# A change to a kernel

A Trainium2 kernel in Tile. Each change is traced through the code before it is run; then its result is given, and at the end why.

## The inputs

From the reference program:

~~~python
D_MODEL = 1024
BATCH = 1
SEQ = 512
DEPTH = 1
D_MIX = 2 * D_MODEL
D_ML = D_MIX // 2
N_ML_HEADS = 4
ML_HEAD_DIM = D_ML // N_ML_HEADS
QK_CONV = 4
ML_CHUNK = 128
D_CV = D_MIX - D_ML
CV_KERNEL = 31
N_IN = 2 * D_ML + D_ML + D_ML + 2 * N_ML_HEADS + 2 * D_CV
D_FF = ((8 * D_MODEL // 3 + 127) // 128) * 128
FFN_KERNEL = 3
N_MOD = 6
EPS = 1e-6
kernel_name = "hymba_style_mlstm_conformer_convffn_block"
_drawn_inputs = setup_inputs
def setup_inputs(seed: int = 0) -> dict:
    key = jax.random.key(seed)
    ks = jax.random.split(key, 24)
    def nrm(k, shape, scale):
        return jax.random.normal(k, shape, jnp.float32) * scale
    def gain(k, shape):
        return 1.0 + nrm(k, shape, 0.05)
    Ly = DEPTH
    fbias = jnp.linspace(3.0, 6.0, N_ML_HEADS, dtype=jnp.float32)[None, :] + nrm(ks[9], (Ly, N_ML_HEADS), 0.1)
    return {
        "x": nrm(ks[0], (BATCH, SEQ, D_MODEL), 1.0),
        "c": nrm(ks[1], (BATCH, D_MODEL), 1.0),
        "ada_w": nrm(ks[2], (Ly, D_MODEL, N_MOD * D_MODEL), 0.5 * D_MODEL ** -0.5),
        "ada_b": nrm(ks[3], (Ly, N_MOD * D_MODEL), 0.02),
        "mix_pre_g": gain(ks[4], (Ly, D_MODEL)),
        "mix_post_g": gain(ks[5], (Ly, D_MODEL)),
        "w_in": nrm(ks[6], (Ly, D_MODEL, N_IN), D_MODEL ** -0.5),
        "qk_conv_w": nrm(ks[7], (Ly, QK_CONV, 2 * D_ML), QK_CONV ** -0.5),
        "qk_conv_b": nrm(ks[8], (Ly, 2 * D_ML), 0.02),
        "igate_b": nrm(ks[10], (Ly, N_ML_HEADS), 0.1),
        "fgate_b": fbias,
        "ml_norm_g": gain(ks[11], (Ly, D_ML)),
        "cv_dw_w": nrm(ks[12], (Ly, CV_KERNEL, D_CV), CV_KERNEL ** -0.5),
        "cv_dw_b": nrm(ks[13], (Ly, D_CV), 0.02),
        "cv_ln_g": gain(ks[14], (Ly, D_CV)),
        "cv_ln_b": nrm(ks[15], (Ly, D_CV), 0.02),
        "w_out": nrm(ks[16], (Ly, D_MIX, D_MODEL), D_MIX ** -0.5),
        "ffn_pre_g": gain(ks[17], (Ly, D_MODEL)),
        "ffn_post_g": gain(ks[18], (Ly, D_MODEL)),
        "ffn_up": nrm(ks[19], (Ly, D_MODEL, 2 * D_FF), D_MODEL ** -0.5),
        "ffn_conv_w": nrm(ks[20], (Ly, FFN_KERNEL, 2 * D_FF), FFN_KERNEL ** -0.5),
        "ffn_conv_b": nrm(ks[21], (Ly, 2 * D_FF), 0.02),
        "ffn_down": nrm(ks[22], (Ly, D_FF, D_MODEL), D_FF ** -0.5),
    }
def setup_inputs(seed=0):
    import zlib
    import numpy as np
    out = dict(_drawn_inputs(seed))
    spreads = {}
    factors = {'mix_pre_g': 3.764,
     'mix_post_g': 3.507,
     'qk_conv_b': 64.0,
     'igate_b': 200.0,
     'ml_norm_g': 5.96,
     'cv_dw_b': 6.54,
     'cv_ln_g': 4.35,
     'cv_ln_b': 22.314,
     'ffn_pre_g': 3.004,
     'ffn_post_g': 3.99,
     'ffn_conv_b': 7.391}
    for name, (base, spread) in spreads.items():
        noise = np.random.default_rng([zlib.crc32(name.encode()), seed]).standard_normal(out[name].shape)
        drawn = base * np.exp(spread * noise) if base else spread * noise
        out[name] = __import__('jax').numpy.asarray(drawn.astype(out[name].dtype))
    for name, factor in factors.items():
        out[name] = (out[name] * factor).astype(out[name].dtype)
    return out
~~~

## The kernel

This version passes the check below. Parts that the changes do not touch are left out, as marked.

~~~python
from contextlib import ExitStack, contextmanager
import numpy as np
import concourse.bass as bass
import concourse.tile as tile
from concourse import mybir
from concourse._compat import with_exitstack
from concourse.masks import make_identity
F32 = mybir.dt.float32
F32R = mybir.dt.float32r
BF16 = mybir.dt.bfloat16
AF = mybir.ActivationFunctionType
ALU = mybir.AluOpType
PSUM = bass.MemoryType.PSUM
P = 128
D = 1024
T = 512
KT = D // P
NT = T // P
H = 4
DH = 256
DFF = 2816
NF = DFF // P
CK = 31
LATER = 100000
EPS = 1e-6
SLOTS = 44
ADAS = 2
SIDE = 5
CVS = 4
WSLOTS = 20
RAWS = 2
# ... lines 32 to 38 stand in the diff
    VEC[_name] = (_n, _n + _w)
    _n += _w
NVEC = _n
MIX = [*range(6), *range(8, 14), 6, 7, 14, 15]
@with_exitstack
def decoder_layer(ctx, tc, w_glu0, x, xT, c, adaT, vecs, w_glu, w_qko, w_v0, w_v, w_out, w_up, w_down, out):
    nc = tc.nc
    V, S, G, PE = nc.vector, nc.scalar, nc.gpsimd, nc.tensor
    const = ctx.enter_context(tc.tile_pool(name="const", bufs=1))
    slots = ctx.enter_context(tc.tile_pool(name="slots", bufs=SLOTS))
    wpool = ctx.enter_context(tc.tile_pool(name="wpool", bufs=WSLOTS))
    raws = ctx.enter_context(tc.tile_pool(name="raws", bufs=RAWS))
    upool = ctx.enter_context(tc.tile_pool(name="upool", bufs=1))
    dram = ctx.enter_context(tc.tile_pool(name="dram", bufs=1, space=bass.MemoryType.DRAM))
    adas = ctx.enter_context(tc.tile_pool(name="adas", bufs=ADAS))
    vpool = ctx.enter_context(tc.tile_pool(name="vpool", bufs=2))
    cvs = ctx.enter_context(tc.tile_pool(name="cvs", bufs=CVS))
    small = ctx.enter_context(tc.tile_pool(name="small", bufs=6))
    psum = ctx.enter_context(tc.tile_pool(name="psum", bufs=1, space=PSUM))
    @contextmanager
    def in_order():
        traced = nc.cur_bb.bb.instructions
        first = traced[-1]
        yield
        a = next(i for i in reversed(range(len(traced))) if traced[i] is first) + 1
        last = {}
        for ins in traced[a:]:
            if ins.engine in (V.engine, S.engine, G.engine):
                if ins.engine in last:
                    tc.add_manual_dep(ins, last[ins.engine].name, mybir.DependencyInfo(mybir.DependencyClass.NoSync, mybir.DependencyReason.DATA),
                                      reason="program order")
                last[ins.engine] = ins
    @contextmanager
    def given_order(table, heads_of):
        traced = nc.cur_bb.bb.instructions
        first = traced[-1]
        yield
        a = next(i for i in reversed(range(len(traced))) if traced[i] is first) + 1
        for eng, text in table.items():
            mine = [ins for ins in traced[a:] if ins.engine == eng.engine]
            runs = [[int(z) for z in t.split("-")] for t in text.split()]
            order = [k for r in runs for k in range(r[0], r[-1] + 1)]
            assert sorted(order) == list(range(len(mine)))
            for k, n in zip(order, order[1:]):
                tc.add_manual_dep(mine[n], mine[k].name, mybir.DependencyInfo(mybir.DependencyClass.NoSync, mybir.DependencyReason.DATA),
                                  reason="written order")
            if eng in heads_of:
                ahead = next(ins for ins in reversed(traced[:a]) if ins.engine == eng.engine)
                tc.add_manual_dep(mine[order[heads_of[eng]]], ahead.name, mybir.DependencyInfo(mybir.DependencyClass.NoSync, mybir.DependencyReason.DATA),
                                  reason="written order")
    def slot(name, dt=F32):
        return slots.tile([P, T], dt, tag="t", name=name)
    def mmbank(name):
        return psum.tile([P, T], F32, tag="mm", bufs=4, name=name)
    def atbank(name):
        return psum.tile([P, T], F32, tag="at", bufs=2, name=name)
    cspool = tc.tile_pool(name="cspool", bufs=1, space=PSUM)
    cps = cspool.__enter__().tile([P, D], F32, name="cps")
    cvpool = []
    def cvbank(name):
        return cvpool[0].tile([P, T], F32, tag="cv", name=name)
    ident = const.tile([P, P], F32, name="ident")
    make_identity(nc, ident)
    ones = const.tile([P, P], F32, name="ones")
    V.memset(ones, 1.0)
    tri = const.tile([P, P], F32, name="tri")
    G.affine_select(out=tri, in_=ones, pattern=[[1, P]], compare_op=ALU.is_ge, fill=0.0, base=0, channel_multiplier=-1)
    cmask = const.tile([P, P], F32, name="cmask")
    V.memset(cmask, 0.0)
    G.affine_select(out=cmask, in_=cmask, pattern=[[1, P]], compare_op=ALU.is_ge, fill=1e30, base=0, channel_multiplier=-1)
    zero = const.tile([P, 1], F32, name="zero")
    V.memset(zero, 0.0)
    mhalf = const.tile([P, NT], F32, name="mhalf")
# ... lines 112 to 123 stand in the diff
    def vcols(name, i, n):
        a = VEC[name][0] + i
        return vec[:, a : a + n]
    for hf in range(2):
# ... lines 128 to 133 stand in the diff
        if i % 6 < 4 and 24 <= i < 40:
            r = spare[0][:, 2 * (i % 6) : 2 * (i % 6) + 2, :].rearrange("p j t -> p (j t)")
        else:
            r = adas.tile([P, D], F32, tag="ada", name=f"ada_{i}")
        nc.scalar.dma_start(r, adaT[i // 2][:, (i % 2) * D : (i % 2 + 1) * D])
        junk = small.tile([P, D], BF16, tag="junk", bufs=1, name=f"junk_{i}")
        t = V.scalar_tensor_tensor(out=junk, in0=r, scalar=1.0, in1=cb, op0=ALU.mult, op1=ALU.mult, accum_out=mod[:, i : i + 1])
        tc.add_manual_dep(t.ins, behind.ins.name, mybir.DependencyInfo(mybir.DependencyClass.NoSync, mybir.DependencyReason.DATA),
                          reason="order on VectorE")
    def ada_done(a, b):
        V.tensor_tensor(out=mod[:, a:b], in0=mod[:, a:b], in1=vcols("ada_b", a, b - a), op=ALU.add)
    def w_split(src, name, pool=None, tag="w", eng=None):
        n = src.shape[1]
        pool = pool or wpool
        hi = pool.tile([P, T], F32R, tag=tag, name=f"{name}h")
        lo = pool.tile([P, T], F32R, tag=tag, name=f"{name}l")
        S.activation(hi[:, :n], src, AF.Copy)
        (eng or G).tensor_tensor(out=lo[:, :n], in0=src, in1=hi[:, :n].bitcast(F32), op=ALU.subtract)
        return hi, lo
    def w_load(view, name, pool=None, tag="w"):
        n = view.shape[1]
        r = raws.tile([P, 2048], F32, tag="raw", name=name)
        nc.sync.dma_start(r[:, :n], view)
        return [w_split(r[:, a : min(a + T, n)], f"{name}_{a}", pool, tag) for a in range(0, n, T)]
    def blk(pieces, b):
        hi, lo = pieces[b // 4]
        a = (b % 4) * P
        return hi[:, a : a + P], lo[:, a : a + P]
    def mm3(ps, a, b, start, stop):
        PE.matmul(ps, a[0], b[0], start=start, stop=False)
        PE.matmul(ps, a[0], b[1], start=False, stop=False)
        PE.matmul(ps, a[1], b[0], start=False, stop=stop)
    def colsum(acc, n, name):
        ps = atbank(name)
        for i in range(n // P):
            PE.matmul(ps[:, i : i + 1], acc[:, i * P : (i + 1) * P], ones[:, :1], start=True, stop=True)
        return ps
    def bcast(col, n, name, bank=atbank):
        ps = bank(name)
        for i in range(n // P):
            PE.matmul(ps[:, i * P : (i + 1) * P], col[:, i : i + 1].to_broadcast([P, P]), ident, start=True, stop=True)
        return ps
    def rms_bcast(ps, n, scale, name, bank=atbank):
        m = n // P
        t = small.tile([P, NT], F32, tag="rt", name=f"{name}_t")
        V.tensor_scalar(out=t[:, :m], in0=ps[:, :m], scalar1=scale, scalar2=EPS, op0=ALU.mult, op1=ALU.add)
        r = small.tile([P, NT], F32, tag="rr", name=f"{name}_r")
        G.tensor_tensor(out=r[:, :m], in0=t[:, :m], in1=mhalf[:, :m], op=ALU.pow)
        return bcast(r, n, f"{name}_b", bank)
    def rms_factor(acc, n, scale, name):
        return rms_bcast(colsum(acc, n, f"{name}_s"), n, scale, name)
    RD = float(D) ** 0.5
    first = []
    def first_load(k):
        r = raws.tile([P, 2048], F32, tag="raw", name=f"ada{k}")
        for i in range(2):
# ... lines 190 to 196 stand in the diff
    TURNED = KT // 2
    def x_turn(tt, xs):
        dg = slot(f"dg{tt}")[:, :P]
        V.tensor_scalar(out=dg, in0=ident, scalar1=xs[:, 1:], scalar2=None, op0=ALU.mult)
        for j in range(TURNED):
            PE.matmul(xT_ps[j][:, tt * P : (tt + 1) * P], xn[tt][j // NT][:, j % NT * P : (j % NT + 1) * P], dg, start=True, stop=True)
# ... lines 203 to 209 stand in the diff
                               accum_out=part[k][:, i : i + 1])
    xT_ps = [mmbank(f"xT{j}") for j in range(TURNED)]
    rb_ps = atbank("rb")
    last = None
    for tt in range(NT):
        if tt == 2:
            bp1 = const.tile([P, KT], F32, name="bp1")
            V.tensor_scalar(out=bp1, in0=vcols("ada_b", 0, 2 * KT).rearrange("p (j two) -> p j two", two=2)[:, :, 0], scalar1=1.0, scalar2=None,
                            op0=ALU.add)
            g32 = const.tile([P, KT], F32, name="g32")
            V.tensor_scalar(out=g32, in0=vcols("mix_pre_g", 0, KT), scalar1=RD, scalar2=None, op0=ALU.mult)
        xsq = small.tile([P, 2], F32, tag="adap", name=f"xsq{tt}")
        S.activation(xjunks[0], xn[tt][0], AF.Square, accum_out=xsq[:, :1])
        V.scalar_tensor_tensor(out=xjunks[1], in0=xn[tt][1], scalar=1.0, in1=xn[tt][1], op0=ALU.mult, op1=ALU.mult, accum_out=xsq[:, 1:])
        if tt == 1:
            S.activation(cb, cps, AF.Silu)
            cspool.__exit__(None, None, None)
# ... lines 227 to 236 stand in the diff
    xr = [slot(f"xr{j}") for j in range(KT)]
    def x_out(j, eng):
        if eng is S:
            S.activation(xr[j], xT_ps[j], AF.Copy)
        else:
            V.tensor_copy(xr[j], xT_ps[j])
    def u_tiles(name):
        hi = upool.tile([P, KT, T], F32R, tag="uh", name=f"{name}h")
        lo = upool.tile([P, KT, T], F32R, tag="ul", name=f"{name}l")
        return hi, lo, [(hi[:, j, :], lo[:, j, :]) for j in range(KT)]
    _, _, u = u_tiles("u")
    def make_u(j, src, n, gs, sh, rb, hi, lo, name):
        t = slots.tile([P, T], F32, tag="t", name=f"{name}t")[:, :n]
        V.scalar_tensor_tensor(out=t, in0=src, scalar=gs, in1=rb, op0=ALU.mult, op1=ALU.mult)
        S.activation(hi, t, AF.Identity, bias=sh)
        V.scalar_tensor_tensor(out=lo, in0=t, scalar=sh, in1=hi.bitcast(F32), op0=ALU.add, op1=ALU.subtract)
    glu_ps = {}
    G0 = 8
    glu_w = {}
    def glu_weights(i):
        glu_w[i] = w_load(w_glu[i], f"wglu{i}")
    banks0 = [mmbank(f"glu{i}") if i < 4 else atbank(f"glu{i}") if i < 6 else cvbank(f"glu{i}") for i in range(G0)]
    def passes(wk, k, which):
        for a, b in ((0, 0), (1, 0), (0, 1)):
            for i in which:
                PE.matmul(banks0[i], blk(wk, i)[a], u[k][b], start=k == 0 and a == b, stop=False)
    for k in range(KT):
        wk = {}
        r = adas.tile([P, D], F32, tag="ada", name=f"wglu0_{k}")
        nc.sync.dma_start(r, w_glu0[k])
        if k == 0:
            w_hi = wpool.tile([P, T], F32R, tag="w", name="wglu0_0_1h")
            S.activation(w_hi, r[:, T:], AF.Copy)
        if k + 1 < KT:
            first_load(k + 1)
        if k == 6:
            nc.sync.dma_start(vec[:, FIRST:], vecs[:, FIRST:])
        if 2 <= k <= TURNED + 1:
            j = TURNED + k - 2
# ... lines 276 to 282 stand in the diff
            w_lo = wpool.tile([P, T], F32R, tag="w", name="wglu0_0_1l")
            V.tensor_tensor(out=w_lo, in0=r[:, T:], in1=w_hi.bitcast(F32), op=ALU.subtract)
            wk[1] = w_hi, w_lo
            S.activation(hi, xT_ps[0], AF.Identity, scale=gs, bias=sh)
            S.activation(rb, rb_ps, AF.Copy)
            V.tensor_scalar(out=xr[0], in0=xT_ps[0], scalar1=gs, scalar2=sh, op0=ALU.mult, op1=ALU.add)
            V.tensor_tensor(out=lo, in0=xr[0], in1=hi.bitcast(F32), op=ALU.subtract)
            wk[0] = w_split(r[:, :T], "wglu0_0_0", eng=V)
            for j in range(1, TURNED):
                x_out(j, S)
            for i in range(2):
                ada_sum(1, i)
            passes(wk, k, (6, 7, 4, 5))
            passes(wk, k, range(4))
            continue
        if k >= TURNED:
            V.scalar_tensor_tensor(out=xr[k], in0=xr[k], scalar=gs, in1=rb, op0=ALU.mult, op1=ALU.mult)
        for b in range(2):
            wk[b] = w_split(r[:, b * T : (b + 1) * T], f"wglu0_{k}_{b}", eng=V)
        if k < TURNED:
            S.activation(hi, xr[k], AF.Identity, scale=gs, bias=sh)
            S.activation(xr[k], xr[k], AF.Identity, scale=gs, bias=sh)
        else:
            S.activation(hi, xr[k], AF.Identity, bias=sh)
        if k + 1 < KT:
            ada_sum(k + 1, 0)
        if k < TURNED:
            V.tensor_tensor(out=lo, in0=xr[k], in1=hi.bitcast(F32), op=ALU.subtract)
        else:
            last_u = V.scalar_tensor_tensor(out=lo, in0=xr[k], scalar=sh, in1=hi.bitcast(F32), op0=ALU.add, op1=ALU.subtract)
        if k + 1 < KT:
            ada_sum(k + 1, 1)
        if k < 4:
            passes(wk, k, range(G0))
        else:
            for i, ps in enumerate(banks0):
                mm3(ps, blk(wk, i), u[k], False, k == KT - 1)
    opening.__exit__(None, None, None)
    body = given_order({
        V: (
            "21 10 252 42 22 8-9 0-3 68 43-44 69 45 70 46 71 47 72 48 73 49 4 74 50 75 51 76 52 77 53 78 54 79 55 80 56 81 5 57 82 58 83 59 84 60 85 61 86 62 87 63 "
            "88 64 6 89 65 90 66 91 67 92-93 96-98 123 99 124 94-95 7 100 125 11 101 126 102 12 127 103 128 104 13 129 105 130 106 14 131 107 132 108 15 133 109 "
            "16-17 134 110 18 135 23 111 19 136 24 112 20 137 25 113 138 26 114 139 27 115 140 28 116 32 29 141 117 33 30 142 118 31 143 119 37 34 144 120 35 38 "
            "145 36 150 39 146 121-122 151 147 40 152-153 41 154-161 176 206 162 177 207 163 178 180 148-149 164 181 165 182 211-212 166 183 208 167 184 209 168 "
            "185 210 169 213 186 170 214 187 171 215 188 172 216 189 173 217 190 174 218 191-192 175 179 193 220 306 194 221 195 246 222 196 223 197 251 224 198 "
            "225 199 226 200 227 201 228 247-250 202 229 253 203 255 230 204 254 231 256-257 232 258 205 219 233-237 262 238 259 263 239 260 240 261 241-243 264 "
            "244 265-266 268-270 245 267 294 271 295 272 296 273-277 297 278 298 279 299 280-283 347 300 284-286 301-304 287-288 305 289-292 356-357 293 358 307 "
            "309 359 308 360 310-311 361 312 362-365 316 313 317 314-315 318-326 332-333 327 334-335 328-331 336-337 339-346 338 348-349 351 350 353 352 354-355 "
            "374 366 368 367 369-370 372 371 373 375 377 379 381 383 385 387 389 376 378 380 382 384 386 388 390-396 398 397 399-400 417 401-409 418-421 410-416 "
            "422 424 423 425-479 482-485 480 486-487 481 488-490 498-499 491-494 500 495 501 496-497 502-504 508-510 512 511 513 505-506 514-515 507 516-518 522 "
            "519-520 523 521 527 524 528 525 529 531 530 526 532-533 535 534 536 546-547 537-543 548 544 549-550 545 551-830 833 837 839 845 834 838 843 831 835 "
            "844 849 832 851 836 850 855 840 856 841-842 846-848 852-853 857 854 858-859 863 860 864 861 865 862 866-867 869 868 873-874 879 870 880 871-872 "
            "875-877 881 878 882-902"
        ),
        S: (
            "291 4 292 5-7 0 9-10 1 71-74 11 2-3 12 75 70 14 77-78 15 79 16-17 80 19-20 8 81 21-22 82 24-25 13 26-29 18 30-31 76 85 39 83 93 40 23 86-88 84 89-90 "
            "32-33 41 34 42-45 35-36 46 37-38 47 51 48-50 109 53 110 52 111-112 55 54 113-114 57 56 59 115 91 101 116 60 94-96 58 61 117 92 97 118 62 98 63-69 99 "
            "119 123 120-121 102-104 166 122 100 105 167 131 106 168-169 133 135-136 138-139 137 140 132 176-177 141 134 151-153 178 107 179 142-143 154 124-126 "
            "155-156 108 180 157 127-128 181 158-165 170-172 182 173 183 174 184 175 129 185 192 144-146 130 186 147 187-188 148 225 189 226 190 227 149 191 228 "
            "200 202-203 193-195 205-206 204 150 207 235 196 201 197 236 208 210-212 237 209 238 213-216 239-240 217-224 229 198 293 230 294 199 231 295 241 232 "
            "242 233 243 296 234 244 297-298 245 349 246-247 350 281 248 282 249 283 250 284 251 253-254 256-257 255 258 252 301-302 259 261-263 260 303-304 264 "
            "268-269 265-266 270 267 271 323-324 272-280 285-288 325 289 326 290 345 339 346-347 340 348 299-300 341 305-307 309 308 311 342 313 310 315 317 319 "
            "362 321 312 363 314 364 316 327 330 318 320 322 328 331 365 329 332-335 380 336-338 381-383 343-344 384 368-370 351 361 371 352 372 353 373-374 354 "
            "375 366 355 367 356 385 357 386-387 358 388 359 389 360 390-395 376-377 396 378 397 379 398-403 432-433 404-407 434-435 408-414 436-437 415-418 428 "
            "419 438-439 420-425 457-460 426-427 429-430 476-479 440 431 441-444 480-482 454 483 445 491-493 455 494 448 446-447 495-496 450 449 452 456 451 497 "
            "453 461 498 510-511 464-465 512 462 513 466 514-515 467 463 516 484 517 470 468-469 472 518 471 474 473 519 475 520 485 521-523 487 486 488 524 489 "
            "499 525 490 526 500 527-528 501 504 529 502-503 505-506 508 507 530 509 531-807 813 810 814 818 808 811 819 823 809 812 824 828 815 829 816-817 "
            "820-822 825-827 830-832 835 833 836 834 837-839 843-844 848 840 849 841-842 845-847 850-859"
        ),
        G: (
            "0-5 36 6 37 7 38 8 39 9 41 10-13 42 14-15 43 16-17 44 18-23 40 24 45-46 25 47-50 26-35 68-74 51 75 54 53 55 76 52 77 56 78 57 79 58 61 97 60 62 59 98 "
            "63 99 64 100-103 65 104 67 80 66 81 94 105 82 106 95 83 96 107-109 84 110 87 86 85 88 111-112 89 123 90 124-125 91 126 93 113-114 92 127 115 128 116 "
            "129-130 120-122 131-132 117 119 118 133-138 142-149 139-141 151-154 150 158-166 155-157 167-197 202-205 210-211 198-201 212-217 206-209 218-307"
        ),
    }, {V: 5, S: 1})
    body.__enter__()
    for i, ps in enumerate(banks0):
        glu_ps[i // 2, i % 2] = ps
# ... lines 361 to 364 left out
    def glu_gate(i):
        t = slot(f"gt{i}")
        S.activation(t, glu_ps[i, 1], AF.Tanh, scale=0.5)
        V.scalar_tensor_tensor(out=t, in0=t, scalar=1.0, in1=glu_ps[i, 0], op0=ALU.add, op1=ALU.mult)
# ... lines 369 to 381 left out
    cvw = const.tile([P, CK * KT], F32, name="cvw")
    behind(V.tensor_scalar(out=cvw, in0=vcols("cv_dw_w", 0, CK * KT), scalar1=0.5, scalar2=None, op0=ALU.mult), last_u)
    vs = [None] * H
    SPLIT = (H - 1,)
    gz = const.tile([P, NT, 2 * H], F32, name="gz")
    GB = 2 * H
    def make_v(h):
# ... lines 389 to 408 left out
        for tt, ps in enumerate(banks):
# ... lines 410 to 412 left out
            if h == 0:
                V.tensor_tensor(out=gz[:, tt, :], in0=ps[:, DH : DH + GB], in1=vcols("gate_b", 0, GB), op=ALU.add)
# ... lines 415 to 421 left out
        V.tensor_tensor(out=lo, in0=z, in1=hi.bitcast(F32), op=ALU.subtract)
        return hi, lo
    def conv4(ps, i, name):
        t = slot(f"{name}c")
        w = lambda tap: vcol("qk_conv_w", tap * 16 + i)
        S.activation(t, ps, AF.Identity, bias=vcol("qk_conv_b", i), scale=w(3))
        for d in range(1, 4):
            last_conv4[0] = V.scalar_tensor_tensor(out=t[:, d:], in0=ps[:, : T - d], scalar=w(3 - d), in1=t[:, d:], op0=ALU.mult, op1=ALU.add)
        S.activation(t, t, AF.Silu)
        return t
    ghalf = const.tile([P, KT], F32, name="ghalf")
    behind(V.tensor_scalar(out=ghalf, in0=vcols("ml_norm_g", 0, KT), scalar1=0.5, scalar2=None, op0=ALU.mult), last_u)
# ... lines 434 to 437 left out
    def head_load(h):
        pieces = []
        for part in range(3):
            pieces += w_load(w_qko[3 * h + part], f"wqko{h}_{part}")
# ... lines 442 to 458 left out
    def attention(h):
# ... lines 460 to 463 left out
        for cc in range(NT):
            n = NS[cc]
            sp = atbank(f"s{h}_{cc}")
            for d in range(2):
                if two:
                    mm3(sp[:, :n], [z[:, cc * P : (cc + 1) * P] for z in ks[d]], [z[:, cc * P :] for z in qs[d]], d == 0, d == 1)
                else:
                    PE.matmul(sp[:, :n], ks[d][:, cc * P : (cc + 1) * P], qs[d][:, cc * P :], start=d == 0, stop=d == 1)
            V.scalar_tensor_tensor(out=E[h][cc], in0=sp[:, :n], scalar=DH**-0.5, in1=E[h][cc], op0=ALU.mult, op1=ALU.mult)
# ... lines 473 to 479 left out
        for tt in range(NT):
            o = atbank(f"o{h}_{tt}")
            for cc in range(tt + 1):
                a = (tt - cc) * P
                if two:
                    (eh, el), (vh, vl) = [z[:, a : a + P] for z in E[h][cc]], vs[h][cc]
                    PE.matmul(o[:, : DH + 2], eh, vh, start=cc == 0, stop=False)
                    PE.matmul(o[:, :DH], eh, vl, start=False, stop=False)
                    PE.matmul(o[:, : DH + 2], el, vh, start=False, stop=cc == tt)
                else:
                    PE.matmul(o[:, : DH + 2], E[h][cc][:, a : a + P], vs[h][cc], start=cc == 0, stop=cc == tt)
# ... lines 491 to 498 left out
        V.tensor_tensor(out=dm, in0=dm, in1=em[:, :, h], op=ALU.max)
        G.tensor_tensor(out=dm, in0=dm, in1=dm, op=ALU.mult)
        G.tensor_tensor(out=ssq, in0=ssq, in1=dm, op=ALU.add)
        G.tensor_tensor(out=fac, in0=ssq, in1=mhalf, op=ALU.pow)
        for tt in range(NT):
            hv = hn[tt // 2][:, (tt % 2) * DH : (tt % 2 + 1) * DH]
            V.tensor_scalar(out=hv, in0=hv, scalar1=fac[:, tt : tt + 1], scalar2=None, op0=ALU.mult)
        yield
        for e in range(2):
            tp = atbank(f"hT{h}_{e}")
            for tt in range(NT):
                src = hn[tt // 2][:, (tt % 2) * DH + e * P : (tt % 2) * DH + (e + 1) * P]
                PE.transpose(tp[:, tt * P : (tt + 1) * P], src, ident)
            t = so[e]
            V.scalar_tensor_tensor(out=t, in0=t, scalar=1.0, in1=tp, op0=ALU.add, op1=ALU.mult)
# ... lines 514 to 516 left out
            last_lo[0] = V.scalar_tensor_tensor(out=lo, in0=t, scalar=g, in1=hi.bitcast(F32), op0=ALU.mult, op1=ALU.subtract)
# ... lines 518 to 520 left out
    def g16(name):
        return const.tile([P, NT, H], F32, name=name)
# ... lines 523 to 525 left out
    S.activation(fe, fa, AF.Exp, scale=-1.0)
    V.tensor_scalar(out=fu, in0=fe, scalar1=1.0, scalar2=None, op0=ALU.add)
    S.activation(fl, fu, AF.Ln)
    V.reciprocal(fr, fu)
    V.scalar_tensor_tensor(out=fa, in0=fu, scalar=-1.0, in1=fe, op0=ALU.add, op1=ALU.subtract)
    V.tensor_tensor(out=fr, in0=fr, in1=fa, op=ALU.mult)
    V.tensor_tensor(out=fl, in0=fl, in1=fr, op=ALU.subtract)
    V.scalar_tensor_tensor(out=lf, in0=fpre, scalar=0.0, in1=fl, op0=ALU.min, op1=ALU.subtract)
# ... lines 534 to 541 left out
    Ms = const.tile([P, T], F32R, name="Ms")
    V.memset(Ms.bitcast(F32), 0.0)
    rowsel = const.tile([P, H], F32R, name="rowsel")
    V.tensor_tensor(out=rowsel, in0=ident[:, :H], in1=ident[:, LOW : LOW + H], op=ALU.add)
    def make_E(h):
        mb = atbank(f"Mb{h}")
        PE.matmul(mb, rowsel[:, h : h + 1].to_broadcast([P, P]), Ms, start=True, stop=True)
        md = slot(f"Md{h}")
        V.tensor_tensor(out=md.rearrange("p (t m) -> p t m", t=NT), in0=mb.rearrange("p (t m) -> p t m", t=NT),
                        in1=cmask[:, None, :].to_broadcast([P, NT, P]), op=ALU.add)
# ... lines 552 to 563 left out
    for d in range(NT):
        PE.matmul(fps[:, d * H : NT * H], ones if d else tri, lf[:, : NT - d, :].rearrange("p t h -> p (t h)"), start=d == 0, stop=d == NT - 1)
    Fc, ga = g16("Fc"), g16("ga")
    V.tensor_copy(Fc, fv)
    V.tensor_tensor(out=ga, in0=gz[:, :, :H], in1=Fc, op=ALU.subtract)
    head_proj(0, 3)
    aps = atbank("aT")
    for tt in range(NT):
        PE.matmul(aps[:H, tt * P : (tt + 1) * P], ga[:, tt, :], ident, start=True, stop=True)
    Mr = slot("Mr")[:H, :]
    V.tensor_tensor_scan(out=Mr, data0=aps[:H, :], data1=zero[:H, :].to_broadcast([H, T]), initial=0.0, op0=ALU.max, op1=ALU.max)
    S.activation(Ms[:H, :], Mr, AF.Copy)
    V.tensor_tensor(out=Ms[LOW : LOW + H, :], in0=Mr, in1=Ms[:H, :].bitcast(F32), op=ALU.subtract)
# ... lines 577 to 579 left out
    for tt in range(NT):
        PE.matmul(mv[:, tt, :], Mr[:, tt * P : (tt + 1) * P], ident[:H, :H], start=True, stop=True)
    em = g16("em")
    V.tensor_tensor(out=em, in0=Fc, in1=mv, op=ALU.add)
    S.activation(em, em, AF.Exp, scale=-1.0)
    V.tensor_scalar(out=em, in0=em, scalar1=EPS**0.5, scalar2=None, op0=ALU.mult)
    head_proj(0, 5)
    make_E(0)
    RD = float(D) ** 0.5
    gains = const.tile([P, 4 * KT], F32, name="gains")
    rows_d = [dram.tile([D], F32, tag=f"row{i}", name=f"row_d{i}") for i in range(4)]
    def send_rows(a, n, queue=nc.scalar):
        ps = mmbank(f"gT{a}") if a == KT else atbank(f"gT{a}")
        PE.transpose(ps[:n, :P], gains[:, a : a + n], ident)
# ... lines 594 to 597 left out
    def row(i, make, name, queue=nc.scalar):
        rows = make(name) if make is not cvtile else [make(f"{name}r{hf}") for hf in range(2)]
        for hf, r in enumerate(rows):
            queue.dma_start(r, rows_d[i][hf * T : (hf + 1) * T].partition_broadcast(P))
        return rows
    def gain(i, first, g):
        V.scalar_tensor_tensor(out=gains[:, i * KT : (i + 1) * KT], in0=mod[:, first : first + KT], scalar=RD, in1=vcols(g, 0, KT),
                               op0=ALU.mult, op1=ALU.mult)
    x1_d = [[dram.tile([P, T], F32, tag=f"x1d{tt}_{hf}", name=f"x1d{tt}_{hf}") for hf in range(2)] for tt in range(NT)]
# ... lines 607 to 610 left out
        S.activation(junk, src, AF.Square, accum_out=col)
    def token_factor(sq, name):
        t = small.tile([P, 1], F32, tag="tt", name=f"{name}t")
        V.tensor_scalar(out=t, in0=sq[:, :1], scalar1=sq[:, 1:2], scalar2=D * EPS, op0=ALU.add, op1=ALU.add)
# ... lines 615 to 621 left out
    msq = const.tile([P, 2 * NT], F32, name="msq")
    def wo_rows(hf, g):
        return w_load(w_out[hf, g], f"wo{hf}_{g}")
# ... lines 625 to 629 left out
        for tt, ps in enumerate(mixa):
            mm3(ps, (hy[k][0][:, tok(tt)], hy[k][1][:, tok(tt)]), wo[0][n % 4], n == 0, n == 2 * KT - 1)
    ys = [None] * KT
    ysum = const.tile([P, T], F32, name="ysum")
    ysq = const.tile([P, T], F32, name="ysq")
    last_tap = [None]
    def cv_block(j, behind=None):
        tc.cur_priority += LATER
        cp = cvbank(f"cv{j}")
        w = lambda tap: cvw[:, tap * KT + j : tap * KT + j + 1]
        S.activation(cp, cvx[j], AF.Identity, bias=vcol("cv_dw_b", j), scale=w(CK - 1))
# ... lines 641 to 650 left out
        for d in range(SIDE + 1, CK):
            last_tap[0] = V.scalar_tensor_tensor(out=cp[:, d:], in0=cvx[j][:, : T - d], scalar=w(CK - 1 - d), in1=cp[:, d:], op0=ALU.mult, op1=ALU.add)
# ... lines 653 to 661 left out
        if j:
            mean_of = ys[0] if j == 1 else ysum
            dl = cvtile(f"ydl{j}")
            V.scalar_tensor_tensor(out=dl, in0=mean_of, scalar=-1.0 / j, in1=y, op0=ALU.mult, op1=ALU.add)
# ... lines 666 to 673 left out
    def norm_mean():
        tot = cvbank("ytot")
        PE.matmul(tot, ones, ysum, start=True, stop=True)
        dm = cvtile("ydm")
        V.scalar_tensor_tensor(out=dm, in0=tot, scalar=-1.0 / P, in1=ysum, op0=ALU.mult, op1=ALU.add)
        S.activation(dm, dm, AF.Square, scale=KT**-0.5)
        V.tensor_tensor(out=ysq, in0=ysq, in1=dm, op=ALU.add)
        for j in range(KT):
            V.scalar_tensor_tensor(out=ys[j], in0=tot, scalar=-1.0 / D, in1=ys[j], op0=ALU.mult, op1=ALU.add)
# ... lines 683 to 685 left out
    def norm_rows():
        yb = rms_bcast(yr[0], T, 1.0 / D, "ry", cvbank)
        for j in range(KT):
            V.tensor_tensor(out=ys[j], in0=ys[j], in1=yb, op=ALU.mult)
            S.activation(ys[j], ys[j], AF.Silu, bias=vcol("cv_ln_b", j), scale=vcol("cv_ln_g", j))
# ... lines 691 to 729 left out
    gain(0, 16, "mix_post_g")
# ... lines 731 to 758 left out
    x1 = [[slot(f"x1_{tt}_{hf}") for hf in range(2)] for tt in range(NT)]
    wide1 = vpool.tile([P, 2 * T + 8], F32, tag="vh", name="g1r")
    g1r = row(0, lambda n: [wide1[:, :T], wide1[:, T : 2 * T]], "g1")
    for tt in range(NT):
        for hf in range(2):
            nc.scalar.dma_start(x1[tt][hf], x[tok(tt), hf * T : (hf + 1) * T])
    for tt, ps in enumerate(mixa):
        V.tensor_tensor(out=mg[tt], in0=ps, in1=g1r[0], op=ALU.mult)
        sq_sum(ps, msq[:, 2 * tt : 2 * tt + 1], f"mixa{tt}")
    banks = [atbank(f"mixb{tt}") if tt < 2 else cvbank(f"mixb{tt}") for tt in range(NT)]
# ... lines 769 to 771 left out
        for tt, ps in enumerate(banks):
            mm3(ps, (hy[k][0][:, tok(tt)], hy[k][1][:, tok(tt)]), wo[n_ % 4], n_ == 0, False)
    V.scalar_tensor_tensor(out=gains[:, KT : 2 * KT], in0=sc2[:, :, 0], scalar=1.0, in1=vcols("ffn_pre_g", 0, KT), op0=ALU.add, op1=ALU.mult)
    V.tensor_scalar(out=gains[:, KT : 2 * KT], in0=gains[:, KT : 2 * KT], scalar1=RD, scalar2=None, op0=ALU.mult)
# ... lines 776 to 781 left out
    def chain_sums(tt):
        ps = banks[tt]
        sq_sum(ps, msq[:, 2 * tt + 1 : 2 * tt + 2], f"mixb{tt}")
        un = adas.tile([P, D], F32, tag="ada", name=f"un{tt}")
        uns[tt] = [un[:, :T], un[:, T:]]
        V.tensor_tensor(out=uns[tt][1], in0=ps, in1=g1r[1], op=ALU.mult)
        return token_factor(msq[:, 2 * tt : 2 * tt + 2], f"rm{tt}")
    def chain_x(tt, r):
        xsq = small.tile([P, 2], F32, tag="xsq", name=f"xsq{tt}")
        for hf, m in enumerate((mg[tt], uns[tt][1])):
            V.scalar_tensor_tensor(out=x1[tt][hf], in0=m, scalar=r, in1=x1[tt][hf], op0=ALU.mult, op1=ALU.add)
            sq_sum(x1[tt][hf], xsq[:, hf : hf + 1], f"x1_{tt}_{hf}")
        for hf, un in enumerate(uns[tt]):
            V.tensor_tensor(out=un, in0=x1[tt][hf], in1=gs2r[hf], op=ALU.mult)
        return token_factor(xsq, f"rf{tt}")
    def chain_u(tt, r):
        for hf, un in enumerate(uns[tt]):
            V.scalar_tensor_tensor(out=un, in0=un, scalar=r, in1=sh2r[hf], op0=ALU.mult, op1=ALU.add)
    turned = {}
    def turn_tile(tt):
        turned[tt] = [atbank(f"xT{tt}_{hf}") for hf in range(2)]
        for tp, un in zip(turned[tt], uns[tt]):
            for i in range(NT):
                PE.transpose(tp[:, i * P : (i + 1) * P], un[:, i * P : (i + 1) * P], ident)
    def turn_out(tt):
        for hf, tp in enumerate(turned[tt]):
            js = slice(NT * hf, NT * (hf + 1))
            part = tp.rearrange("p (j t) -> p j t", j=NT)
            hi, lo = (z[:, tt // 2, js, (tt % 2) * P : (tt % 2 + 1) * P] for z in (u2h, u2l))
            S.activation(hi, part, AF.Copy)
            last_lo[0] = V.tensor_tensor(out=lo, in0=part, in1=hi.bitcast(F32), op=ALU.subtract)
# ... lines 813 to 839 left out
    with in_order():
        for tt in range(3):
# ... lines 842 to 870 left out
        early.append([cvbank(f"up2_{half}") for half in range(2)])
# ... lines 872 to 881 left out
    for tt in range(NT):
        for hf in range(2):
            nc.scalar.dma_start(x1_d[tt][hf], x1[tt][hf])
    def halves(z):
        return z.rearrange("p (h t) -> p h t", h=2)
    def conv3(ps, i, name):
        t = cvtile(f"{name}c")
        w = lambda tap: vcol("ffn_conv_w", tap * 44 + i)
        S.activation(t, ps, AF.Identity, bias=vcol("ffn_conv_b", i), scale=w(2))
        for d in range(1, 3):
            V.scalar_tensor_tensor(out=t[:, d:], in0=ps[:, : T - d], scalar=w(2 - d), in1=t[:, d:], op0=ALU.mult, op1=ALU.add)
# ... lines 893 to 910 left out
        V.tensor_tensor(out=s1, in0=a21, in1=a22, op=ALU.add)
        V.tensor_tensor(out=a21, in0=a11, in1=a21, op=ALU.subtract)
        V.tensor_tensor(out=s2, in0=s1, in1=a11, op=ALU.subtract)
        V.tensor_tensor(out=s4, in0=a12, in1=s2, op=ALU.subtract)
# ... lines 915 to 941 left out
        V.tensor_tensor(out=b22, in0=b22, in1=b12, op=ALU.subtract)
        V.tensor_tensor(out=b12, in0=b12, in1=b11, op=ALU.subtract)
        V.tensor_tensor(out=b11, in0=b22, in1=b11, op=ALU.add)
        V.tensor_tensor(out=b21, in0=b21, in1=b11, op=ALU.subtract)
# ... lines 946 to 960 left out
        S.activation(lo, src, AF.Copy, scale=-1.0)
        G.dma_start(lo, src, accum_op=ALU.add)
        return hi, lo
    def form_product(ps, w, b, start, stop):
        for k in range(NT):
            a = tuple(z[:, k * P : (k + 1) * P] for z in w)
            for n, (x, y) in enumerate(((a[0], b[k][0]), (a[0], b[k][1]), (a[1], b[k][0]))):
                PE.matmul(ps, x, y, start=start and k == 0 and n == 0, stop=stop and k == NT - 1 and n == 2, skip_group_check=True)
# ... lines 969 to 981 left out
        V.tensor_tensor(out=u2, in0=X[:, :HT], in1=p15[:, :HT], op=ALU.add)
        V.tensor_tensor(out=Z[:, :HT], in0=Z[:, :HT], in1=u2, op=ALU.add)
        V.tensor_tensor(out=X[:, HT:], in0=X[:, HT:], in1=u2, op=ALU.add)
        V.tensor_tensor(out=Z[:, HT:], in0=Z[:, :HT], in1=p15[:, HT:], op=ALU.add)
# ... lines 986 to 993 left out
    def plain_unit(i):
# ... lines 995 to 1002 left out
        bank = cvbank if i == SUNITS[0] - 1 else mmbank
        return [plain_half(bank(f"up{i}_{half}"), pieces, half * KT) for half in range(2)]
    def unit_out(i, a, g, F):
        S.activation(g, g, AF.Silu)
        V.tensor_tensor(out=F[:, (i % 2) * T : (i % 2 + 1) * T], in0=a, in1=g, op=ALU.mult)
    def ada_fetch(i):
        r = adas.tile([P, D], F32, tag="ada", name=f"ada_{i}")
        nc.scalar.dma_start(r, adaT[i // 2][:, (i % 2) * D : (i % 2 + 1) * D])
        return r
    def ada_add(i, r):
        junk = small.tile([P, D], BF16, tag="junk", bufs=1, name=f"junk_{i}")
        V.scalar_tensor_tensor(out=junk, in0=r, scalar=1.0, in1=cb, op0=ALU.mult, op1=ALU.mult, accum_out=mod[:, i : i + 1])
# ... lines 1015 to 1045 left out
        V.tensor_tensor(out=t3, in0=b22, in1=b12, op=ALU.subtract)
        V.tensor_tensor(out=b12, in0=b12, in1=b11, op=ALU.subtract)
        V.tensor_tensor(out=b22, in0=b22, in1=b12, op=ALU.subtract)
# ... lines 1049 to 1066 left out
    fsq = const.tile([P, 2 * NT], F32, name="fsq")
    def load_g2(m):
        nc.sync.dma_start(kept[:, m % 5, :], g2_d[ORDER[m]])
    def part(form, q):
# ... lines 1071 to 1073 left out
    def prod1(m, which):
        (a11, s3), (s1, s2) = (halves_of(z) for z in (pairs[ORDER[m]] if m < NM - SPILLED else again[ORDER[m]]))
        ps, form, w = {"p1": (p1, a11, "b1"), "p5": (p5, s1, "t1"), "p7": (p7, s3, "t3"), "p6": (p6, s2, "t2")}[which]
        for q in range(2):
            mm3(ps[q], part(form, q), w1[m][w], m == 0, m == NM - 1)
# ... lines 1079 to 1093 left out
        behind_turn(V.tensor_tensor(out=r[2], in0=r[0], in1=r[2], op=ALU.subtract))
# ... lines 1095 to 1124 left out
    with in_order():
# ... lines 1126 to 1128 left out
        V.tensor_tensor(out=a11, in0=a11, in1=a21, op=ALU.subtract)
        V.tensor_tensor(out=a21, in0=a21, in1=a22, op=ALU.add)
# ... lines 1131 to 1133 left out
        V.tensor_tensor(out=a11, in0=a22, in1=a11, op=ALU.subtract)
# ... lines 1135 to 1138 left out
        before = i - 1, conv3(pa, i - 1, f"fa{i - 1}"), pg
        for m in range(MS, NM):
# ... lines 1141 to 1146 left out
            pa = plain_half(cvbank(f"up{j}_0"), value, 0)
# ... lines 1148 to 1172 left out
            if m == NM - 2:
                send_rows(3 * KT, KT)
                early_raw = adas.tile([P, D], F32, tag="ada", name="wd1_0")
                load1(0, [slot("wd1_0t"), early_raw[:, :T], early_raw[:, T:], slot("wd1_0b")])
            if m == NM - 1:
                wide = adas.tile([P, D], F32, tag="ada", name="g2r")
# ... lines 1179 to 1202 left out
            pg = plain_half(cvbank(f"up{j}_1"), gate, 0)
# ... lines 1204 to 1212 left out
            if m == MS + 4:
                ada_done(40, 48)
                gain(3, 40, "ffn_post_g")
# ... lines 1216 to 1223 left out
        p6 = [cvbank(f"p6_{q}") for q in range(2)]
# ... lines 1225 to 1290 left out
    def prod2(m, which, q):
        a12, a22, s4 = g2[m]
        ps, form, w = {"p2": (p1, a12, "b2"), "p3": (p5, s4, "b4"), "p4": (p7, a22, "t4")}[which]
        a, b = part(form, q), w2[m][w]
        for i, (x, y) in enumerate(((a[0], b[0]), (a[0], b[1]), (a[1], b[0]))):
            PE.matmul(ps[q], x, y, start=False, stop=m == NM - 1 and i == 2, skip_group_check=True)
    for q in range(2):
        sq_sum(sp5[q], fsq[:, 2 * (2 + q) + 1 : 2 * (2 + q) + 2], f"c22_{q}")
    for q in range(2):
        V.tensor_tensor(out=sp5[q], in0=sp5[q], in1=g2r[1], op=ALU.mult)
    xrs = []
    for m in range(NM):
# ... lines 1303 to 1305 left out
        if m > 1:
            forms2(m)
            w2[m] = parts2(m) if m < M2 else parts2(m, 2, 3) | parts2(m, 0, 2)
        for tt in {1: (0, 1), 2: (2,), 3: (3,)}.get(m, ()):
            xrs.append([cvtile(f"xr{tt}_{hf}") if tt < 2 else slot(f"xr{tt}_{hf}") for hf in range(2)])
            for hf in range(2):
                nc.sync.dma_start(xrs[tt][hf], x1_d[tt][hf])
        if m + 3 < NM:
            load2(m + 3)
        if m + 5 < NM:
            load_g2(m + 5)
        if 0 < m < M2:
            for which in ("p2", "p3", "p4"):
                for n in (0, 1) if m == 1 else (m,):
                    for q in range(2):
                        prod2(n, which, q)
    def last_products(tt):
        for which in ("p2", "p3") if tt < 2 else ("p4",):
            for m in range(M2, NM):
                prod2(m, which, tt % 2)
    def last(tt, hf):
        if tt >= 2:
            return p7[tt % 2] if hf == 0 else sp5[tt % 2]
        return (p5 if hf else p1)[tt]
    def last_square(tt, hf):
        sq_sum(last(tt, hf), fsq[:, 2 * tt + hf : 2 * tt + hf + 1], f"dn{tt}_{hf}")
    scaled = {(2 + q, 1): sp5[q] for q in range(2)}
    def last_scale(tt, hf):
        scaled[tt, hf] = m = slot(f"fo{tt}_{hf}")
        V.tensor_tensor(out=m, in0=last(tt, hf), in1=g2r[hf], op=ALU.mult)
    def last_factor(tt):
        return token_factor(fsq[:, 2 * tt : 2 * tt + 2], f"ro{tt}")
    def last_out(tt, r, hf):
        m = scaled[tt, hf]
        V.scalar_tensor_tensor(out=m, in0=m, scalar=r, in1=xrs[tt][hf], op0=ALU.mult, op1=ALU.add)
        (nc.scalar if hf and tt == 1 else nc.sync).dma_start(out[tok(tt), hf * T : (hf + 1) * T], m)
    with in_order():
        last_products(2)
        last_products(3)
        last_square(2, 0)
        r2 = last_factor(2)
        last_scale(2, 0)
        last_out(2, r2, 1)
        last_out(2, r2, 0)
        last_products(0)
        last_square(3, 0)
        r3 = last_factor(3)
        last_scale(3, 0)
        last_out(3, r3, 1)
        last_out(3, r3, 0)
        last_square(0, 0)
        last_scale(0, 0)
        last_products(1)
        last_square(0, 1)
        r0 = last_factor(0)
        last_scale(0, 1)
        last_out(0, r0, 0)
        last_out(0, r0, 1)
        last_square(1, 0)
        last_scale(1, 0)
        last_square(1, 1)
        r1 = last_factor(1)
        last_scale(1, 1)
        last_out(1, r1, 0)
        last_out(1, r1, 1)
    body.__exit__(None, None, None)
def _layout(i):
    f = lambda n: np.asarray(i[n])
    c_ = np.ascontiguousarray
    w_in = f("w_in")[0]
    def cols(w, n0):
        return w[:, n0 : n0 + P].reshape(-1, P, P).transpose(1, 0, 2)
    def tiles(w, starts, per):
        blocks = [cols(w, s).reshape(P, -1) for s in starts]
        return c_(np.stack([np.concatenate(blocks[a : a + per], 1) for a in range(0, len(blocks), per)]))
    vec = lambda v: v.reshape(-1, P).T
    taps = lambda w: np.concatenate([vec(r) for r in w], 1)
    gate_b = np.concatenate([f("igate_b")[0], f("fgate_b")[0]])
# ... lines 1384 to 1391 stand in the diff
    vw = lambda w: c_(w.reshape(2, 4, P, -1).transpose(0, 2, 1, 3).reshape(2, P, -1))
    parts = [vecs[n] if n in vecs else vec(f(n)[0]) for n in VEC]
    qko = [(base + h * DH + e * P) for h in range(H) for base in (0, D, 3 * D) for e in range(2)]
    a0 = 4 * D + 2 * H
    wo = f("w_out")[0]
    return {
        "w_glu0": c_(np.stack([cols(w_in, a0 + b * D + j * P) for j in range(4) for b in range(2)]).transpose(2, 1, 0, 3).reshape(KT, P, 8 * P)),
        "x": c_(f("x")[0]),
        "xT": c_(f("x")[0].T.reshape(KT, P, T)[KT // 2 :]),
        "c": c_(f("c")[0]),
        "adaT": c_(adaT.reshape(24, 2, P, D).transpose(0, 2, 1, 3).reshape(24, P, 2 * D)),
        "vecs": c_(np.concatenate(parts, 1)),
        "w_glu": tiles(w_in, [a0 + b * D + j * P for j in range(KT) for b in range(2)], 2),
        "w_qko": tiles(w_in, qko, 2),
        "w_v0": vw(np.concatenate([w_in[:, 2 * D : 2 * D + DH], w_in[:, 4 * D : a0]], 1)),
        "w_v": c_(np.stack([vw(w_in[:, 2 * D + h * DH : 2 * D + (h + 1) * DH]) for h in range(1, H)])),
        "w_out": c_(wo.reshape(2 * KT, P, 2, T)[MIX].reshape(4, NT, P, 2, T).transpose(3, 0, 2, 1, 4).reshape(2, 4, P, 4 * T)),
        "w_up": tiles(f("ffn_up")[0], [b * DFF + j * P for j in range(NF) for b in range(2)], 2),
        "w_down": c_(f("ffn_down")[0].reshape(NF // 2, 2, P, 2, T).transpose(0, 2, 1, 3, 4).reshape(NF // 2, P, 4, T)[:, :, [2, 0, 1, 3]]
                     .reshape(NF // 2, P, 2 * D)),
    }
def kernel(**inputs):
    import concourse.bacc as bacc
    from concourse.bass_utils import run_bass_kernel_spmd
    nc = bacc.Bacc("TRN2", target_bir_lowering=False, num_devices=1, dynamic_dma_scratch_size=1024)
    arrays, args = {}, []
    for name, a in _layout(inputs).items():
        arrays[f"in_{name}"] = a
        args.append(nc.dram_tensor(f"in_{name}", a.shape, mybir.dt.from_np(a.dtype), kind="ExternalInput").ap())
    out = nc.dram_tensor("out", (T, D), F32, kind="ExternalOutput").ap()
    with tile.TileContext(nc, schedule_with_timeline_sim=True) as tc:
        with tc.manual_schedule(engines={mybir.EngineType.SP, mybir.EngineType.PE}):
            decoder_layer(tc, *args, out)
    r = run_bass_kernel_spmd(nc, [arrays], core_ids=[0])
    got = r.results[0]["out"]
    return got.reshape(1, T, D)
~~~

## The check

Each version is built for the chip and then run in the instruction-level simulator with its race detector on. The run must end, and the outputs must be finite and agree with the reference within bounds. A version can fail by a data race, a semaphore race, a deadlock, NaN or inf, wrong values, a read of memory that it has not written, or a refusal by the build. The simulator fills memory that was never written with NaN and refuses most reads of bytes that still belong to an earlier tile. Tile gives a tile its slot at its first write; tiles of one tag take their slots in the order in which the code first writes them, while other ready work may be reordered; a deadlock over slots is found when the kernel is built. The race detector takes semaphore waits and drains, with what follows from them, as order. Queue order serves between TensorE's matmuls and transposes, except in the row-tile case below; on another engine it does not order a compute instruction's write after an earlier compute instruction's read, whatever the distance. It also counts as data races, when nothing orders them, two engines on one PSUM bank and 32-partition quadrant, reads included; two matmuls from different row tiles of one tiling mode into one bank and quadrant; and two Pool instructions in which different Q7 cores both read or both write the same 16 partitions, the cores being counted from each operand's start partition. A wait on an engine's compute instruction covers its earlier compute instructions. Most reads of SBUF or PSUM bytes last written under another tensor's name are refused, padding included.

## Change 1, to the kernel above

~~~diff
--- before.py
+++ after.py
@@ -32,7 +32,7 @@
 VEC = {}
 _n = 0
 for _name, _w in [
-    ("ada_b", 48), ("mix_pre_g", 8), ("mix_post_g", 8), ("ffn_pre_g", 8), ("ffn_post_g", 8),
+    ("c_col", 8), ("ada_b", 48), ("mix_pre_g", 8), ("mix_post_g", 8), ("ffn_pre_g", 8), ("ffn_post_g", 8),
     ("ml_norm_g", 8), ("cv_dw_b", 8), ("cv_ln_g", 8), ("cv_ln_b", 8), ("qk_conv_b", 16),
     ("ffn_conv_b", 44), ("qk_conv_w", 64), ("cv_dw_w", 248), ("ffn_conv_w", 132), ("gate_b", 32),
 ]:
@@ -112,12 +112,16 @@
     V.memset(mhalf, -0.5)
     vec = const.tile([P, NVEC], F32, name="vec")
     cb = const.tile([P, D], F32, name="cb")
+    FIRST = VEC["mix_pre_g"][1]
+    nc.scalar.dma_start(vec[:, :FIRST], vecs[:, :FIRST])
     nc.sync.dma_start(cb[:1, :], c.rearrange("(a n) -> a n", a=1))
     xall = upool.tile([P, NT, D], F32, tag="ul", name="xall")
     xn = [[xall[:, tt, hf * T : (hf + 1) * T] for hf in range(2)] for tt in range(NT)]
-    for tt in range(NT):
+    for tt in range(2):
+        for hf in range(2):
+            (nc.scalar if hf else nc.sync).dma_start(xn[tt][hf], x[tt * P : (tt + 1) * P, hf * T : (hf + 1) * T])
+    for tt in range(2, NT):
         (nc.scalar if tt % 2 else nc.sync).dma_start(xall[:, tt, :], x[tt * P : (tt + 1) * P, :])
-    FIRST = VEC["mix_pre_g"][1]
     def vcol(name, i):
         a = VEC[name][0] + i
         return vec[:, a : a + 1]
@@ -128,6 +132,8 @@
         PE.matmul(cps[:, hf * T : (hf + 1) * T], ones[:1, :], cb[:1, hf * T : (hf + 1) * T], start=True, stop=True)
     first_silu = const.tile([P, 1], F32, name="first_silu")
     S.activation(first_silu, zero, AF.Silu)
+    scol = const.tile([P, KT], F32, name="scol")
+    S.activation(scol, vcols("c_col", 0, KT), AF.Silu)
     mod = const.tile([P, 48], F32, name="mod")
     spare = []
     def ada_block(i, behind):
@@ -190,7 +196,6 @@
             nc.sync.dma_start(r[:, i * D : (i + 1) * D], adaT[k][:, i * D : (i + 1) * D])
         first.append(r)
     first_load(0)
-    nc.scalar.dma_start(vec[:, :FIRST], vecs[:, :FIRST])
     opening = in_order()
     opening.__enter__()
     xjunks = [slot(f"xjunk{hf}") for hf in range(2)]
@@ -203,7 +208,7 @@
         PE.matmul(rb_ps[:, tt * P : (tt + 1) * P], ones, dg, start=True, stop=True)
     part = {}
     def ada_sum(k, i):
-        if i == 0:
+        if k not in part:
             part[k] = small.tile([P, 2], F32, tag="adap", name=f"adap{k}")
         junk = small.tile([P, D], BF16, tag="junk", bufs=1, name=f"junk{k}_{i}")
         V.scalar_tensor_tensor(out=junk, in0=first[k][:, i * D : (i + 1) * D], scalar=1.0, in1=cb, op0=ALU.mult, op1=ALU.mult,
@@ -227,10 +232,13 @@
             cvpool.append(ctx.enter_context(tc.tile_pool(name="cvpool", bufs=2, space=PSUM)))
         if tt:
             x_turn(tt - 1, last)
+        if tt == NT - 1:
+            scale_ps = cvbank("scale0")[:, :1]
+            for k in range(KT):
+                PE.matmul(scale_ps, first[0][:, k * P : (k + 1) * P], scol[:, k : k + 1], start=k == 0, stop=k == KT - 1)
         last = small.tile([P, 2], F32, tag="gsk", name=f"xs{tt}")
         V.tensor_scalar(out=last[:, :1], in0=xsq[:, :1], scalar1=xsq[:, 1:], scalar2=D * EPS, op0=ALU.add, op1=ALU.add)
         G.tensor_tensor(out=last[:, 1:], in0=last[:, :1], in1=mhalf[:, :1], op=ALU.pow)
-    ada_sum(0, 0)
     x_turn(NT - 1, last)
     rb = slot("rb_s")
     ada_sum(0, 1)
@@ -276,7 +284,7 @@
             nc.sync.dma_start(xr[j], xT[j - TURNED])
         gsk = small.tile([P, 2], F32, tag="gsk", name=f"gsk{k}")
         gs, sh = gsk[:, :1], gsk[:, 1:]
-        V.tensor_scalar(out=gs, in0=part[k][:, :1], scalar1=bp1[:, k : k + 1], scalar2=g32[:, k : k + 1], op0=ALU.add, op1=ALU.mult)
+        V.tensor_scalar(out=gs, in0=part[k][:, :1] if k else scale_ps, scalar1=bp1[:, k : k + 1], scalar2=g32[:, k : k + 1], op0=ALU.add, op1=ALU.mult)
         V.tensor_scalar(out=sh, in0=part[k][:, 1:], scalar1=vcol("ada_b", 2 * k + 1), scalar2=None, op0=ALU.add)
         hi, lo = u[k]
         if k == 0:
@@ -1384,8 +1392,9 @@
     ada_order = [b * KT + j for j in range(KT) for b in (1, 0)] + [2 * KT + j for j in range(KT)]
     ada_order += [b * KT + j for j in range(KT) for b in (4, 3)] + [5 * KT + j for j in range(KT)]
     adaT = f("ada_w")[0].T.reshape(48, P, D)[ada_order]
+    adaT[0] = adaT[0].reshape(P, KT, P).transpose(2, 1, 0).reshape(P, D)
     vecs = {
-        "ada_b": vec(f("ada_b")[0])[:, ada_order],
+        "c_col": vec(f("c")[0]), "ada_b": vec(f("ada_b")[0])[:, ada_order],
         "gate_b": np.broadcast_to(np.tile(gate_b, NT), (P, NT * 2 * H)),
         "qk_conv_w": taps(f("qk_conv_w")[0]), "cv_dw_w": taps(f("cv_dw_w")[0]), "ffn_conv_w": taps(f("ffn_conv_w")[0]),
     }
~~~

### Trace

1. Hunks in diff order.
 - VEC gains "c_col" (8 columns) in front, so every later name shifts by 8.
 - `FIRST` and the load of `vec[:, :FIRST]` move above the loads of x. x tiles 0 and 1 now arrive as [128, 512] halves on two queues.
 - `scol` [128, 8] is new in `const`, written by a ScalarE Silu.
 - The old vec load goes, so the last instruction before `in_order()` is now a load of `first_load(0)`.
 - `ada_sum` creates `part[k]` on `if k not in part`.
 - At tt == 3 a PSUM tile of tag "cv", `scale0`, is filled by 8 matmuls. `ada_sum(0, 0)` goes.
 - `gs` for k == 0 reads `scale_ps`.
 - `_layout` rearranges `adaT[0]` and supplies `c_col`.

2. Column offsets. c_col is 0..8, ada_b 8..56, mix_pre_g 56..64, so `FIRST = VEC["mix_pre_g"][1]` is 64. The opening reads c_col, ada_b and mix_pre_g, all below 64. The k == 6 load writes `vec[:, FIRST:]`, which is disjoint and complete. On the host, `parts` is built `for n in VEC`, and `vecs` holds "c_col", so both sides shift alike. Closed.

3. Does the host data agree with the matmul? `vec(f("c")[0])` is `reshape(-1, P).T`, so entry [q, k] is c[128k + q], and `scol[q, k]` is its Silu. `adaT[0]` was [p, d], d = 128k + q. `reshape(P, KT, P)` gives [p, k, q], `transpose(2, 1, 0)` gives [q, k, p], and the final reshape puts row q, column 128k + p.
 The slice `first[0][:, k * P : (k + 1) * P]` is therefore lhsT[q, p] for block k. The product over q, summed over k = 0..7, is the dot of row p of the weight with silu(c), which is what `ada_sum(0, 0)` gave.

4. Could the host assignment overwrite what it reads? Fancy indexing by `[ada_order]` makes a fresh writable array, and the right-hand final reshape merges axes whose strides do not chain, so it copies. `adaT[1]`, the shift block, keeps its layout, and `ada_sum(0, 1)` reads it from columns D..2D: `reshape(24, 2, P, D).transpose(0, 2, 1, 3)` puts block 0 in the first half and block 1 in the second. The printed later fetches, `adaT[i // 2]`, serve modulation columns from 16 up where their indices show; the callers of `ada_block` are left out.

5. x halves. For tt = 0 and 1, `xn[tt][hf]` is `xall[:, tt, hf*T:...]`, loaded from x rows tt*128 on, columns hf*512 on. For tt = 2 and 3 whole rows are loaded. All 4 × 1024 columns are written once under the name xall, before the Square and matmul reads, with Tile tracking the DMA waits.

6. `scol`. `vcols` is defined above the use. Its read depends on the vec DMA, which has no predecessor but its place in the ScalarE queue. The activation lies before the opening, so it carries no in-order edge, and nothing it needs waits on the opening. Its only readers are the 8 matmuls. No cycle is visible.

7. Operand legality. The matmul has an fp32 stationary [128, 128], an fp32 moving [128, 1] and a [128, 1] fp32 output in one bank; `colsum` has the same shapes. The flags are start at k == 0 and stop at k == 7, one group alone in its bank. The VectorE `tensor_scalar` takes one tensor from PSUM and two pointer scalars from SBUF. The Trainium skill's PSUM page allows one PSUM tensor input, and pointer scalars do not count. Output is SBUF fp32.

8. PSUM space. cps held 2 banks and is closed at tt == 1, when `cvpool` with bufs=2 opens; mm 4 + at 2 + cv 2 = 8. `scale0` is made at tt == 3, after `cvpool` exists. Is its first matmul ordered after ScalarE's read of cps in `S.activation(cb, cps, AF.Silu)`? Before, the first cv write depended on cb through `gs`; now the matmul does not use cb.
 The trace: PE is scheduled manually in program order, and at tt == 3 `x_turn(2, last)` precedes the scale matmuls. Its `dg` needs xs2 from GpSimd, which needs VectorE's sum, which needs `xsq2` from ScalarE's Square at tt == 2. That Square follows the cb Silu in the in-order chain of the opening. A wait on an engine's compute instruction covers its earlier compute instructions, so the bank is free of the reader whatever the pools do.

9. Slots of tag "cv". First writes run scale0, glu6, glu7. scale0 takes one bank, glu6 the other, and glu7 must wait for scale0's release, that is for `gs` of k == 0 on VectorE. Is that a cycle? The first pass is `(6, 7, 4, 5)` with `u[0]`, and `u[0]` hi is `S.activation(hi, xT_ps[0], ..., scale=gs, bias=sh)`. So PE already needs gs there. `gs` needs only the scale matmuls, which come earlier in PE order, and bp1 and g32. No cycle. Later cv tiles find the same two banks with exchanged roles, which carries no dependence.

10. Bank collision. While VectorE reads scale0, could PE write that bank? The next writer is glu7, after gs through hi and through release. The other writes by PE at that time, `x_turn(3)`, go to mm banks and the rb at bank. Closed. glu7's own start=True then resets the bits, so the scale value cannot leak into it.

11. `part[0]`. `ada_sum(0, 1)` now creates it and writes column 1 only. The sole read at k == 0 is `part[k][:, 1:]`, because `part[k][:, :1] if k else scale_ps` skips column 0. For k from 1 to 7, `ada_sum(k + 1, 0)` precedes `ada_sum(k + 1, 1)`, and ada_sum(1, 0) and (1, 1) both run in the k == 0 trip. So no unwritten column is read. Ring order of "adap" is unchanged: xsq0..3, adap0, adap1.

12. raws has two slots. ada0 takes one, ada1 the other, and `first_load(2)` at k == 1 waits for ada0's readers: the scale matmuls and `ada_sum(0, 1)`, both earlier and independent of SP's later loads. The scale matmuls wait on `first_load(0)`, already ahead on SP.

13. Order tables. `given_order` counts only instructions after its entry, and no body line changed, so the `sorted(order)` assertion holds. `in_order` takes `traced[-1]`, now an SP DMA instead of a ScalarE one; only its place is used. The waits of the removed `ada_sum(0, 0)` concerned `first[0]` and cb, which ada_sum(0, 1) handles itself.

14. Space. Growth is 32 B for vec and 32 B for scol. The printed large pools sum to about 205 KB, const and small tiles add tens of KB at most, and the limit of 229376 B less scratch is not far off, but several allocations are left out, so the total cannot be formed. 64 bytes is a small risk.

15. Weighing. No fault stands. The riskiest new access is the matmul into `scale0` over cps's bank; `x_turn(tt - 1, last)` ahead of it closes that through xsq2. Next is glu7's wait on scale0, closed because `u[0]` needs `gs` anyway. The values agree with the removed sum up to fp32 rounding. The forecast is a pass, with the unseen SBUF margin as the remaining doubt.

Verdict before the run: it passes the check (chance of passing: 90 in 100).

### Result

The version passed the check. It also gave the right result on a Trainium2 chip.

## Why change 1 passed

A near version read memory that it had not written, or went out of bounds:

~~~text
RuntimeError: Attempt to read data for sbuf tensor vec_111 (id: 12) accessed memory that's uninitialized
~~~

From that version to this one:

~~~diff
--- before.py
+++ after.py
@@ -113,4 +113,6 @@
     vec = const.tile([P, NVEC], F32, name="vec")
     cb = const.tile([P, D], F32, name="cb")
+    FIRST = VEC["mix_pre_g"][1]
+    nc.scalar.dma_start(vec[:, :FIRST], vecs[:, :FIRST])
     nc.sync.dma_start(cb[:1, :], c.rearrange("(a n) -> a n", a=1))
     xall = upool.tile([P, NT, D], F32, tag="ul", name="xall")
@@ -121,5 +123,4 @@
     for tt in range(2, NT):
         (nc.scalar if tt % 2 else nc.sync).dma_start(xall[:, tt, :], x[tt * P : (tt + 1) * P, :])
-    FIRST = VEC["mix_pre_g"][1]
     def vcol(name, i):
         a = VEC[name][0] + i
@@ -196,5 +197,4 @@
         first.append(r)
     first_load(0)
-    nc.scalar.dma_start(vec[:, :FIRST], vecs[:, :FIRST])
     opening = in_order()
     opening.__enter__()
~~~

The place that could most easily have broken is the new early read `S.activation(scol, vcols("c_col", 0, KT), AF.Silu)`. It takes columns 0 to 8 of `vec`, and it stands in the code well above `opening.__enter__()`. What keeps it right is `nc.scalar.dma_start(vec[:, :FIRST], vecs[:, :FIRST])`, now traced just after `cb` is allocated. `FIRST` is 64 and covers c_col 0..8, ada_b 8..56 and mix_pre_g 56..64. Tile follows accesses in the order they are traced, so a write traced before the read makes the Silu wait for the DMA.

The near version issued that same load only after `first_load(0)`, below the `scol` line. No earlier write of `vec` is printed there, so the read had no producer to wait for. The later load could be ordered only after the read. The message names `vec_111` as uninitialized memory. It does not name the reading instruction; the Silu into `scol` is the only read of `vec` traced between the two places of the load. The first hunk adds the early load and the third removes the late one.

The rule comes from the message and the check's statement on unwritten memory, with Tile's dependency tracking. The new PSUM use also holds: `scale0` is one accumulation group, and its matmuls follow `x_turn(2)`, which waits through `xsq2` on work after the read of `cps`.

The trace in hindsight. The forecast was right. Steps 2 and 6 decided it: step 2 that `FIRST` = 64 covers c_col, step 6 that "Its read depends on the vec DMA". No step that the forecast rests on is proved false. Step 11 has a slip: `if k + 1 < KT` lets the calls `ada_sum(k + 1, ...)` run for k up to 6, not 7; its conclusion stands. Step 6 did not state that this dependence exists because the load is traced above the Silu, the very point on which the near version failed, and step 15 ranked the `scale0` bank as the riskiest access instead. Recounted: the printed pools give 204864 B, matching step 14's "about 205 KB"; `vec` and `scol` grow by 32 B each. Steps 4 and 14 touched left-out lines: the callers of `ada_block` and several allocations. The build and run settle the SBUF margin, and the correct values settle the layout of `adaT[0]`.

To carry over. When a change adds an early read of a tile under Tile, check that the load filling those exact columns is traced above the read; a load written further down gives the read nothing to wait for.
